# A change to a kernel

A Trainium2 kernel in raw Bass. Each change is traced through the code before it is run; then its result is given, and at the end why.

## The inputs

From the reference program:

~~~python
D_MODEL = 1024
BATCH = 1
SEQ = 128
DEPTH = 1
DEC_BATCH = 1
DEC_SEQ = 2048
PAST_LEN = 256
GRID_W = 64
MIX_WIDTH = D_MODEL
POOL_WINDOWS = (2, 4, 8, 16)
POOL_WIDTH = MIX_WIDTH // 4
POOL_GROUP = POOL_WIDTH // len(POOL_WINDOWS)
ATTN_WIDTH = MIX_WIDTH - POOL_WIDTH
N_HEADS = 6
HEAD_DIM = ATTN_WIDTH // (2 * N_HEADS)
V_DIM = 2 * HEAD_DIM
IN_WIDTH = POOL_WIDTH + 3 * ATTN_WIDTH
N_EXPERTS = 16
CAPACITY_FACTOR = 2
D_EXPERT = D_MODEL
ROPE_BASE = 10000.0
EPS = 1e-6
Q_BLOCK = 128
kernel_name = "hybrid_pool_diffattn_ec_moe_diffusion_step"
_drawn_inputs = setup_inputs
def setup_inputs(seed: int = 0) -> dict:
    key = jax.random.key(seed)
    ks = jax.random.split(key, 32)
    f32 = jnp.float32
    nrm = lambda k, shape, s: jax.random.normal(k, shape, f32) * s
    D = D_MODEL
    return {
        "x_prompt": nrm(ks[0], (BATCH, SEQ, D), 1.0),
        "x_sample": nrm(ks[1], (DEC_BATCH, DEC_SEQ, D), 1.0),
        "cache_k": nrm(ks[2], (DEC_BATCH, DEPTH, PAST_LEN, N_HEADS, 2, HEAD_DIM), 1.0),
        "cache_v": nrm(ks[3], (DEC_BATCH, DEPTH, PAST_LEN, N_HEADS, V_DIM), 1.0),
        "c": nrm(ks[4], (DEC_BATCH, D), 1.0),
        "c_ctx": nrm(ks[5], (D,), 1.0),
        "norm1_g": 1.0 + nrm(ks[6], (DEPTH, D), 0.02),
        "norm2_g": 1.0 + nrm(ks[7], (DEPTH, D), 0.02),
        "w_ada": nrm(ks[8], (DEPTH, D, 6 * D), 0.5 * D ** -0.5),
        "b_ada": nrm(ks[9], (DEPTH, 6 * D), 0.02),
        "w_in": nrm(ks[10], (DEPTH, D, IN_WIDTH), D ** -0.5),
        "q_norm_g": 1.0 + nrm(ks[11], (DEPTH, HEAD_DIM), 0.02),
        "k_norm_g": 1.0 + nrm(ks[12], (DEPTH, HEAD_DIM), 0.02),
        "lambda_q1": nrm(ks[13], (DEPTH, HEAD_DIM), 0.1),
        "lambda_k1": nrm(ks[14], (DEPTH, HEAD_DIM), 0.1),
        "lambda_q2": nrm(ks[15], (DEPTH, HEAD_DIM), 0.1),
        "lambda_k2": nrm(ks[16], (DEPTH, HEAD_DIM), 0.1),
        "subln_g": 1.0 + nrm(ks[17], (DEPTH, V_DIM), 0.02),
        "w_pool": nrm(ks[18], (DEPTH, len(POOL_WINDOWS), POOL_GROUP, POOL_GROUP), POOL_GROUP ** -0.5),
        "pool_scale": 1.0 + nrm(ks[19], (DEPTH, POOL_WIDTH), 0.1),
        "w_out": nrm(ks[20], (DEPTH, MIX_WIDTH, D), MIX_WIDTH ** -0.5),
        "w_router": nrm(ks[21], (DEPTH, D, N_EXPERTS), D ** -0.5),
        "w_gate": nrm(ks[22], (DEPTH, N_EXPERTS, D, D_EXPERT), D ** -0.5),
        "w_up": nrm(ks[23], (DEPTH, N_EXPERTS, D, D_EXPERT), D ** -0.5),
        "w_down": nrm(ks[24], (DEPTH, N_EXPERTS, D_EXPERT, D), D_EXPERT ** -0.5),
    }
def setup_inputs(seed=0):
    import zlib
    import numpy as np
    out = dict(_drawn_inputs(seed))
    spreads = {}
    factors = {'cache_k': 6.348,
     'cache_v': 5.296,
     'norm1_g': 2.875,
     'norm2_g': 8.0,
     'q_norm_g': 8.0,
     'k_norm_g': 3.16,
     'lambda_q1': 8.0,
     'lambda_k1': 8.0,
     'lambda_q2': 8.0,
     'lambda_k2': 8.0,
     'subln_g': 8.0,
     'pool_scale': 4.328}
    for name, (base, spread) in spreads.items():
        noise = np.random.default_rng([zlib.crc32(name.encode()), seed]).standard_normal(out[name].shape)
        drawn = base * np.exp(spread * noise) if base else spread * noise
        out[name] = __import__('jax').numpy.asarray(drawn.astype(out[name].dtype))
    for name, factor in factors.items():
        out[name] = (out[name] * factor).astype(out[name].dtype)
    return out
~~~

## The kernel

This version passes the check below. Parts that the changes do not touch are left out, as marked.

~~~python
from contextlib import ExitStack
import numpy as np
import concourse.bass as bass
from concourse import mybir
F32 = mybir.dt.float32
F32R = mybir.dt.float32r
BF16 = mybir.dt.bfloat16
U32 = mybir.dt.uint32
ALU = mybir.AluOpType
ACT = mybir.ActivationFunctionType
AX = mybir.AxisListType.X
P = 128
D = 1024
KD = D // P
T = 2048
TP = 128
NS = T // P
NT = NS + 1
PAST = 256
NPAST = PAST // P
H = 6
HD = 64
POOL = 256
WINDOWS = (2, 4, 8, 16)
KEYS = PAST + T
GRID_W = 64
EPS = 1e-6
LAMBDA_INIT = 0.2
NE = 16
CAP = 2 * T // NE
CAPP = 2 * TP // NE
SLOTS = CAPP + CAP
PAD = 8
MODS = 6 * D
def clear_semaphores(nc, sems):
    with nc.Block() as block:
        @block.gpsimd
        def _(pool):
            for s in sems:
                pool.sem_clear(s)
def clear_spent(pool, sems):
    for s in sems:
        pool.sem_clear(s)
class Bag:
    pass
class Slot:
    def __init__(self, h, i, j=None, odd=0, first=None):
        self.h, self.j, self.odd, self.first = h, j, odd, first
        self.i = i if j is None else first + 2 * j + odd
        ref = i if j is None else first + odd
        self.par = parity(h, ref)
        self.prev_par = 1 - self.par if ref or h >= 2 else 0
        self.zero = j is None and i == 0
        self.front, self.back, self.qkv, self.kq = kinds(h, ref)
def parity(h, i):
    return (max(h, 1) - 1 + i) % 2
def kinds(h, i):
    front = None if h < 1 or h > H else ("prompt" if i == NS else "sample")
    if i:
        back = None if h < 1 or h > H else "sample"
    else:
        back = "prompt" if h >= 2 else None
    return front, back, h < H, (h < H if i else 1 <= h <= H)
def previous(s):
    if s.j is not None:
        return Slot(s.h, None, s.j, s.odd - 1, s.first)
    if s.i:
        return Slot(s.h, s.i - 1)
    return Slot(s.h - 1, NS) if s.h else None
def late(s):
    return s.h == H and not s.zero
def all_steps():
    return [(h, i) for h in range(H + 1) for i in range(NT)] + [(H + 1, 0)]
class Event:
    def __init__(self, sem, per, par=None, sync=None):
        self.sem, self.par, self.sync = sem, par, sync
        self.per, self.start, total = {}, {}, 0
        for step in all_steps():
            n = per(*step, *kinds(*step))
            if par is not None and parity(*step) != par:
                n = 0
            self.start[step], self.per[step] = total, n
            total += n
        self.total = total
    def before(self, s):
        if s.j is None:
            return self.start[(s.h, s.i)]
        base = self.start[(s.h, s.first + s.odd)]
        pair = self.per[(s.h, s.first)] + self.per[(s.h, s.first + 1)]
        return base + pair * s.j if pair else base
    def wait(self, eng, s, k=0):
        value = self.before(s) + k
        if isinstance(value, int):
            if value > 0:
                eng.wait_ge(self.sem, value)
        else:
            assert self.start[(s.h, s.first + s.odd)] + k > 0
            eng.wait_ge(self.sem, value)
            if self.sync and eng is self.sync[0]:
                eng.sem_inc(self.sync[1], 1)
PIECES_FROM, PIECES = 3, 12
PIECE = KD * 3 * P // PIECES
def run_steps(eng, h, body):
    first = PIECES_FROM + (2 if h <= 1 else 0)
    for i in range(first):
        body(Slot(h, i))
    with eng.Fori(0, (NS - 1 - first) // 2) as j:
        for odd in range(2):
            body(Slot(h, None, j, odd, first))
    for i in range(NS - 1, NT):
        body(Slot(h, i))
def stage_heads(nc, g, io, outs, held):
    GROUPS = ((0, 1024), (1024, KEYS))
    LAST_GROUPS = ((0, 1024), (1024, 2048), (2048, KEYS))
    BLOCKS = KEYS // P
    TGROUPS = [[0, 1]] + [list(range(b, b + 4)) for b in range(2, BLOCKS, 4)]
    ACT_COPIES = 4
    W3 = 3 * P
    sems = []
    with ExitStack() as ctx:
        def sb(name, shape, dt=F32):
            return ctx.enter_context(nc.sbuf_tensor(name, shape, dt))
        def lent(name, width):
            with nc.sbuf_tensor(name, [P, width], F32) as x:
                return x[:]
        def sem(name):
            sems.append(held.enter_context(nc.semaphore(name)))
            return sems[-1]
# ... lines 129 to 162 left out
        on = sb("on", [P, P])
# ... lines 164 to 222 left out
        ps_s = ctx.enter_context(nc.psum_tensor("ps_s", [P, 5 * 512], F32))
        ps_t = ctx.enter_context(nc.psum_tensor("ps_t", [P, 2, 512], F32))
        ps_m = ctx.enter_context(nc.psum_tensor("ps_m", [P, 512], F32))
# ... lines 226 to 280 left out
        spent, g.spent = g.spent, sems
        block = ctx.enter_context(nc.Block())
# ... lines 283 to 286 left out
        def pieces(s):
            return (s.j is not None or PIECES_FROM <= s.i < NS - 1) and 1 <= s.h < H - 1
# ... lines 289 to 307 left out
        @block.sync
        def _(sp):
# ... lines 310 to 312 left out
            def load_queries(t, prior):
                if t.front == "sample":
                    s_ready.wait(sp, prior, 0)
                    if t.j is None and t.i < 2:
# ... lines 317 to 428 left out
            def first_pass(s):
# ... lines 430 to 437 left out
                if p is not None and p.kq:
# ... lines 439 to 448 left out
            def load_half(t, prior):
                if prior is not None:
# ... lines 451 to 461 left out
            def body(s):
# ... lines 463 to 467 left out
                if s.j is not None:
# ... lines 469 to 473 left out
                if t.h == H and 1 < t.i < NS if t.j is None else t.h == H:
# ... lines 475 to 480 left out
                elif p.back:
                    save_out(p)
                if s.j is None and s.i < 3 and s.h + 1 < H:
# ... lines 484 to 496 left out
                if s.h == H - 1 and s.j is None and s.i == 2:
# ... lines 498 to 520 left out
        @block.tensor
        def _(pe):
            def scores(s, c):
# ... lines 524 to 535 left out
                for n, (lo, hi) in enumerate(groups_of(s)):
                    if c == 1 and s.front == "sample":
                        exp_done.wait(pe, s, n + 1)
                    elif s.front == "sample" and not s.zero:
# ... lines 540 to 549 left out
                    for first, last in parts_of:
# ... lines 551 to 554 left out
                        elif first > lo and c == 0 and s.back == "prompt":
# ... lines 556 to 564 left out
            def turn(s, n):
# ... lines 566 to 568 left out
                if s.j is None and s.i == 2 and n == 0 and s.h < H:
# ... lines 570 to 575 left out
                elif n >= 2:
# ... lines 577 to 582 left out
            def weighted(s, n):
# ... lines 584 to 589 left out
                if n == 0:
                    qk_copied.wait(pe, s)
                    v_copied.wait(pe, s)
                    mod2_done.wait(pe, s, 1 if late(s) and (s.j is not None or s.i < NS) else 0)
# ... lines 594 to 608 left out
            def project(s, ks):
                if ks[0] == 0:
# ... lines 611 to 619 left out
                    if free is not None:
# ... lines 621 to 719 left out
            def mix_pool(n):
# ... lines 721 to 725 left out
                elif n >= 6 and n % 2:
# ... lines 727 to 765 left out
            def late_body(s):
# ... lines 767 to 771 left out
                if s.j is not None or s.i < NS:
# ... lines 773 to 793 left out
            def body(s):
# ... lines 795 to 818 left out
                if not ahead and s.h == H and (s.j is not None or s.i < NS):
# ... lines 820 to 824 left out
                elif s.back:
# ... lines 826 to 828 left out
                if s.j is None and s.i == 1 and s.h < H:
# ... lines 830 to 845 left out
        @block.scalar
        def _(act):
            def copy_turned(s, n):
                aT_ready.wait(act, s, n + 1)
                if s.h == 1 and s.j is None and s.i == 1 and n == 0:
# ... lines 851 to 896 left out
            def copy_projected(s):
# ... lines 898 to 901 left out
                if s.j is None and s.i == NS:
# ... lines 903 to 943 left out
            def high_pooled(n):
# ... lines 945 to 949 left out
                elif n and not in_cat_b(n):
# ... lines 951 to 975 left out
            def late_body(s):
# ... lines 977 to 980 left out
                if s.j is not None or s.i < NS:
# ... lines 982 to 989 left out
            def body(s):
# ... lines 991 to 1010 left out
                if s.j is None and s.i == 1 and s.h < H:
# ... lines 1012 to 1016 left out
                if s.h == H - 1 and s.j is None and s.i == NS - 1:
# ... lines 1018 to 1023 left out
                if s.j is None and s.i == 1 and s.h < H:
# ... lines 1025 to 1046 left out
        @block.gpsimd
        def _(pool):
# ... lines 1049 to 1052 left out
            def rotate(s):
# ... lines 1054 to 1056 left out
                elif s.h == 1 and s.zero:
# ... lines 1058 to 1090 left out
            def body(s):
                if s.h == H - 1 and s.j is None and s.i == 2:
                    qkv_ready.wait(pool, s)
                    nc.gpsimd.memset(w_lent[:, 4096:6144], 0.0).then_inc(blk_zero, 1)
                if s.h == H - 1 and s.j is None and s.i == NS - 1:
# ... lines 1096 to 1125 left out
        @block.vector
        def _(dve):
# ... lines 1128 to 1343 left out
            def late_body(s):
# ... lines 1345 to 1371 left out
                if s.j is None and s.i == NS:
# ... lines 1373 to 1385 left out
            def body(s):
# ... lines 1387 to 1432 left out
                if s.j is None and s.i == 1 and s.h < H:
# ... lines 1434 to 1486 left out
def stage_output(nc, g, io, outs, held):
    LOOP_FROM, LOOP_PAIRS = 3, 6
    sems = []
    with ExitStack() as ctx:
        def sb(name, shape, dt=F32):
            return ctx.enter_context(nc.sbuf_tensor(name, shape, dt))
        def sem(name):
            sems.append(held.enter_context(nc.semaphore(name)))
            return sems[-1]
# ... lines 1496 to 1514 left out
        ps_y = ctx.enter_context(nc.psum_tensor("ps_y", [P, 2, 2, 512], F32))
        ps_t = ctx.enter_context(nc.psum_tensor("o_ps_t", [P, 2, 512], F32))
        ps_l = ctx.enter_context(nc.psum_tensor("ps_l", [P, 512], F32))
# ... lines 1518 to 1537 left out
        spent, g.spent = g.spent, sems
        block = ctx.enter_context(nc.Block())
        @block.sync
        def _(sp):
            def hold(sem_, value):
                wait_positive(sp, sem_, value)
                if not isinstance(value, int):
                    sp.sem_inc(passed, 1)
            def tile_of(t):
                return bass.ds(t, 1)
            def load(t, par, prompt, before):
                hold(y_ready, t - 1)
                sp.dma_start(cat[:, par].bitcast(F32).rearrange("p k l c -> p (k l c)"),
                             g.cat[tile_of(t)].rearrange("o p k l c -> (o p) (k l c)")).then_inc(cat_in[par], 16)
                hold(x1_done, t - 1)
                src = io["x_prompt"][0] if prompt else io["x_sample"][0].rearrange("(t p) d -> t p d", p=P)[
                    tile_of(t)].rearrange("o p d -> (o p) d")
                sp.dma_start(xt[:, par, :], src).then_inc(x_in[par], 16)
            def store(t, par, prompt, before):
                hold(x1_done, t + 1)
                dst = outs["y_prompt"][0] if prompt else outs["y_sample"][0].rearrange("(t p) d -> t p d", p=P)[
                    tile_of(t)].rearrange("o p d -> (o p) d")
                sp.dma_start(dst, x1[:, par, :]).then_inc(x1_saved[par], 16)
                hold(h2_done, t + 1)
                sp.dma_start(g.h2.rearrange("(t p) d -> t p d", p=P)[tile_of(t)].rearrange("o p d -> (o p) d"),
                             h2[:, par, :]).then_inc(h2_saved[par], 16)
            def body(t, par, prompt, before):
                if isinstance(t, int):
                    if t + 1 < NT:
                        load(t + 1, 1 - par, int(t + 1 == NS), (t + 1) // 2)
                else:
                    load(t + 1, 1 - par, 0, None)
                store(t, par, prompt, before)
            for k in range(KD):
                sp.dma_start(w_raw[:, k, :], io["w_out"][0, k * P:k * P + P, :]).then_inc(wraw_in[k], 16)
                if k == 0:
                    load(0, 0, 0, 0)
            for b in range(2):
                for n, at in enumerate((2, 3, 4)):
                    sp.dma_start(rows[:, b, n, :], g.mod[b, at * D:at * D + D].partition_broadcast(P)).then_inc(rows_in, 16)
            sp.dma_start(g2[:], io["norm2_g"][0].partition_broadcast(P)).then_inc(rows_in, 16)
            sp.dma_start(w_router[:], io["w_router"][0].rearrange("(k p) e -> p k e", p=P)).then_inc(router_in, 16)
            run_tiles(sp, body)
            for q in range(2):
                sp.wait_ge(x1_saved[q], 16 * ((NT + 1 - q) // 2))
                sp.wait_ge(h2_saved[q], 16 * ((NT + 1 - q) // 2))
        @block.tensor
        def _(pe):
            def turn(t, par):
                wait_positive(pe, h2_done, t + 1)
                wait_positive(pe, h2T_done, 2 * t)
                for half in range(2):
                    for k in range(4 * half, 4 * half + 4):
                        mm = nc.tensor.transpose(ps_t[:, half, (k % 4) * P:(k % 4) * P + P], h2[:, par, k * P:k * P + P],
                                                 g.ident[:])
                    mm.then_inc(h2T_ready, 1)
            def logits(t, par):
                if isinstance(t, int) and t == 0:
                    pe.wait_ge(router_in, 16)
                wait_positive(pe, h2T_done, 2 * t + 2)
                wait_positive(pe, lexp_done, t)
                wait_positive(pe, lmax_done, t)
                for k in range(KD):
                    mm = nc.tensor.matmul(ps_l[:, 0:NE], h2T[:, k, :], w_router[:, k, :], start=(k == 0),
                                          stop=(k == KD - 1))
                mm.then_inc(logits_ready, 1)
            def body(t, par, prompt, before):
                wait_positive(pe, cat_in[par], 16 * before + 16)
                wait_positive(pe, gated, 2 * t - 2)
                for k in range(KD):
                    if isinstance(t, int) and t == 0:
                        pe.wait_ge(whi, k + 1)
                        pe.wait_ge(wlo, k + 1)
                    for a, b in ((0, 0), (0, 1), (1, 0)):
                        for half in range(2):
                            mm = nc.tensor.matmul(ps_y[:, par, half, :], cat[:, par, k, a, :],
                                                  w[:, b, k, 512 * half:512 * half + 512],
                                                  start=(k == 0 and a + b == 0), stop=(k == KD - 1 and a == 1))
                    if k == 6 and not (isinstance(t, int) and t == 0):
                        turn(t - 1, 1 - par)
                mm.then_inc(y_ready, 1)
                if not (isinstance(t, int) and t == 0):
                    logits(t - 1, 1 - par)
            run_tiles(pe, body)
            turn(NT - 1, 0)
            logits(NT - 1, 0)
        @block.vector
        def _(dve):
# ... lines 1626 to 1669 left out
        @block.scalar
        def _(act):
            for k in range(KD):
                act.wait_ge(wraw_in[k], 16)
                nc.scalar.copy(w[:, 0, k, :], w_raw[:, k, :]).then_inc(whi, 1)
            def exponentials(t):
                wait_positive(act, nmax_done, t + 1)
                wait_positive(act, aff_done, t)
                nc.scalar.activation(lexp[:], ps_l[:, 0:NE], ACT.Exp, bias=nmax[:], accum_out=lsum[:]).then_inc(lexp_done, 1)
            def copies(t):
                wait_positive(act, logits_ready, t)
                for half in range(2):
                    wait_positive(act, h2T_ready, 2 * t + half + 1)
                    nc.scalar.copy(h2T[:, 4 * half:4 * half + 4, :],
                                   ps_t[:, half, :].rearrange("p (k c) -> p k c", c=P)).then_inc(h2T_done, 1)
            def body(t, par, prompt, before):
                if not (isinstance(t, int) and t == 0):
                    copies(t - 1)
                    exponentials(t - 1)
                wait_positive(act, x1_done, t + 1)
                wait_positive(act, ss_done, t)
                wait_positive(act, ms_done, t)
                nc.scalar.activation(junk[:], x1[:, par, :], ACT.Square, accum_out=ss[:, par:par + 1]).then_inc(ss_done, 1)
            run_tiles(act, body)
            copies(NT - 1)
            exponentials(NT - 1)
        @block.gpsimd
        def _(pool):
            def body(t, par, prompt, before):
                wait_positive(pool, ms_done, t + 1)
                wait_positive(pool, scaled, t - 1)
                nc.gpsimd.tensor_tensor(rinv[:, par:par + 1], ms[:, par:par + 1], g.nhalf[:, 0:1],
                                        ALU.pow).then_inc(rinv_done, 1)
            clear_spent(pool, spent)
            run_tiles(pool, body)
def stage_select(nc, g, held):
    ROUNDS, STEPS = 10, 8
    sems = []
    with ExitStack() as ctx:
        def sb(name, shape, dt=F32):
            return ctx.enter_context(nc.sbuf_tensor(name, shape, dt))
        def sem(name):
            sems.append(held.enter_context(nc.semaphore(name)))
            return sems[-1]
# ... lines 1714 to 1735 left out
        ps_c = ctx.enter_context(nc.psum_tensor("ps_c", [P, 512], F32))
        ps_r = ctx.enter_context(nc.psum_tensor("ps_r", [P, NS, NE], F32))
        pad_r = ctx.enter_context(nc.psum_tensor("pad_r", [P, 256], F32))
        ps_rp = ctx.enter_context(nc.psum_tensor("ps_rp", [P, 512], F32))
        ps_w = ctx.enter_context(nc.psum_tensor("ps_w", [P, 4, 512], F32))
# ... lines 1741 to 1745 left out
        spent, g.spent = g.spent, sems
        block = ctx.enter_context(nc.Block())
        def over_tiles(x, n):
            return x.rearrange("p (o e) -> p o e", o=1).broadcast_to([P, n, NE])
        @block.gpsimd
        def _(pool):
            nc.gpsimd.iota(lane[:], [[1, P]], base=P, channel_multiplier=-1).then_inc(made_lanes, 1)
            nc.gpsimd.iota(offset[:, 0:1], [[0, 1]], base=0, channel_multiplier=1).then_inc(made_lanes, 1)
            for n, value in enumerate((1.0, float(RATIO))):
                nc.gpsimd.memset(ones[:, n, :], value).then_inc(set_up, 1)
            pool.wait_ge(set_up, 2)
            for n in range(2):
                nc.gpsimd.affine_select(out=tri[:, n, :], in_=ones[:, n, :], compare_op=ALU.is_gt, fill=0.0, base=0,
                                        pattern=[[1, P]], channel_multiplier=-1).then_inc(tri_made, 1)
            nc.gpsimd.iota(g.slots[:], [[1, CAP]], base=1, channel_multiplier=0,
                           allow_small_or_imprecise_dtypes=True).then_inc(iotas, 1)
            nc.gpsimd.iota(g.vals[:, :, :, 0], [[0, NT], [0, NE]], base=0, channel_multiplier=1,
                           allow_small_or_imprecise_dtypes=True).then_inc(iotas, 1)
            nc.gpsimd.iota(g.vals[:, :, :, 1], [[1, NT], [0, NE]], base=0, channel_multiplier=0,
                           allow_small_or_imprecise_dtypes=True).then_inc(iotas, 1)
            nc.gpsimd.memset(g.tile_off[:], 0.0).then_inc(iotas, 1)
            pool.wait_ge(iotas, 4)
            nc.gpsimd.memset(g.tile_off[:, 0:1], float(T)).then_inc(iotas, 1)
            clear_spent(pool, spent)
        @block.vector
        def _(dve):
# ... lines 1772 to 1853 left out
        @block.scalar
        def _(act):
            for n in (0, 2, 4):
                act.wait_ge(turned, n + 1)
                src = ps_w[:, n, :] if n < 4 else ps_rp[:, 0:P]
                nc.scalar.copy(affT[:, 512 * n:min(512 * n + 512, NT * P)], src).then_inc(turned_s, 1)
        @block.tensor
        def _(pe):
            wide_done, masks_done, sel_done = g.sel_steps
            def count():
                for t in range(NS):
                    nc.tensor.matmul(ps_c[:, 0:NE], ones[:, 0, :], mask[:, t, :], start=(t == 0), stop=(t == NS - 1))
                return nc.tensor.matmul(ps_c[:, NE:2 * NE], ones[:, 1, :], mask[:, NS, :], start=True, stop=True)
            def turn(n):
                pe.wait_ge(spread, n // 2 + 1 if n < 4 else 2)
                for t in range(4 * n, min(4 * n + 4, NT)):
                    at = (t % 4) * P
                    mm = nc.tensor.transpose(ps_w[:, n, at:at + P] if n < 4 else ps_rp[:, 0:P],
                                             wide[:, t].rearrange("p k e -> p (k e)"), g.ident[:])
                mm.then_inc(turned, 1)
            def rank(m, unit):
                nc.tensor.matmul(ps_r[:], tri[:, 0, :], m[:, 0:NS, :], start=True, stop=False, skip_group_check=True)
                for t in range(NS - 1):
                    later = m[:, t:t + 1, :].broadcast_to([P, NS - 1 - t, NE])
                    nc.tensor.matmul(ps_r[:, t + 1:NS, :], ones[:, 0, :], later, start=False, stop=(t == NS - 2),
                                     skip_group_check=True)
                return nc.tensor.matmul(ps_rp[:, 0:NE], tri[:, unit, :], m[:, NS, :], start=True, stop=True)
            for n in range(5):
                turn(n)
            pe.wait_ge(set_up, 2)
            for r in range(ROUNDS):
                pe.wait_ge(tried, r + 1)
                nc.tensor.matmul(ps_c[:, 0:2], same[:], ind[:], start=True, stop=True).then_inc(judged, 1)
            pe.wait_ge(step, wide_done)
            for n in range(2):
                mm = nc.tensor.transpose(ps_c[:, P * n + P:P * n + 2 * P], wide[:, n].rearrange("p k e -> p (k e)"), g.ident[:])
            mm.then_inc(th_ready, 1)
            pe.wait_ge(step, masks_done)
            count().then_inc(counted, 1)
            pe.wait_ge(tri_made, 2)
            rank(equal, 1).then_inc(ranks, 1)
            pe.wait_ge(step, sel_done)
            rank(sel, 0).then_inc(ranks, 1)
def stage_experts(nc, g, io, outs):
    SLABS = 12
    RAW, RING = 4, 3
    TILES = ((0, P), (CAPP, P), (CAPP + P, P))
    sems = []
    with ExitStack() as ctx:
        def sb(name, shape, dt=F32):
            return ctx.enter_context(nc.sbuf_tensor(name, shape, dt))
        def sem(name):
            sems.append(ctx.enter_context(nc.semaphore(name)))
            return sems[-1]
        raw = sb("e_raw", [P, RAW, 2048])
        w = sb("e_w", [P, RING, 2, 2048], F32R)
        hot = sb("hot", [P, NS, CAP], BF16)
        hot_p = sb("hot_p", [P, CAPP], BF16)
        vcur = sb("vcur", [P, NT, 5], BF16)
        found = sb("found", [P, 3, 5])
        gsum = sb("gsum", [P, 3])
        g_next = sb("g_next", [P, 3])
        g_cur = sb("g_cur", [P, 3])
        i_next = sb("i_next", [P, 3], U32)
        i_cur = sb("i_cur", [P, 3], U32)
        xg = sb("xg", [P, 2, D])
        h2p = sb("h2_prompt", [P, D])
        hot_all = sb("hot_all", [P, NE, CAPP])
        xTp = sb("xT_prompt", [P, NE, 2, KD, CAPP], F32R)
        xT = sb("xT", [P, 2, KD, SLOTS], F32R)
        sg_ = sb("silu_g", [P, 2, SLOTS])
        h32 = sb("e_h32", [P, 2, SLOTS])
        hid = sb("hid", [P, 2, KD, SLOTS], F32R)
        yT = sb("e_yT", [P, 2, 2, SLOTS])
        y = sb("e_y", [P, 3, D])
        gate2 = sb("gate2", [P, 2, D])
        ps_gu = ctx.enter_context(nc.psum_tensor("ps_gu", [P, 4, 512], F32))
        ps_d = ctx.enter_context(nc.psum_tensor("ps_d", [P, 3, 512], F32))
        ps_x = ctx.enter_context(nc.psum_tensor("ps_x", [P, 512], F32))
        raw_in = [sem(f"raw_in{q}") for q in range(RAW)]
        w_hi, w_lo, slab_done = sem("e_whi"), sem("e_wlo"), sem("slab_done")
        gate2_in = sem("gate2_in")
        moved, hot_done, listed, found_done, idx_done, gs1, gs2 = (
            sem(n) for n in ("e_moved", "hot_done", "listed", "found_done", "idx_done", "gs1", "gs2"))
        gathered, xT_ready, xT_hi, xT_lo = sem("gathered"), sem("exT_ready"), sem("exT_hi"), sem("exT_lo")
        h2p_in, hot_all_done, xT_placed = sem("h2p_in"), sem("hot_all_done"), sem("exT_placed")
        xTp_ready, xTp_hi, xTp_lo = sem("xTp_ready"), sem("xTp_hi"), sem("xTp_lo")
        silu_done, h32_done, hid_hi, hid_lo = (sem(n) for n in ("silu_done", "eh32_done", "hid_hi", "hid_lo"))
        yT_ready, yT_copied, yT_turned = sem("yT_ready"), sem("yT_copied"), sem("yT_turned")
        y_done, added = sem("y_done"), sem("added")
        passed, found_set = sem("e_passed"), sem("found_set")
        PAIRS = KD // 2
        def turned_at(e, p):
            bank = ps_gu[:, p, :] if isinstance(e, int) and e == 0 else ps_x[:]
            return bank.rearrange("p (k c) -> p k c", k=2)
        def picked_at(p):
            bank = ps_d[:, p, :] if p < 3 else ps_x[:]
            return bank.rearrange("p (k e c) -> p k e c", k=2, e=NE)
        def run_experts(eng, body):
            body(0, False, True)
            with eng.Fori(0, NE - 2) as j:
                body(j + 1, True, True)
# ... lines 1956 to 1962 stand in the diff
            sp.dma_start(h2p[:], g.h2[NS * P:NT * P, :]).then_inc(h2p_in, 16)
            sp.dma_start(gate2[:, 0, :], g.mod[0, 5 * D:6 * D].partition_broadcast(P)).then_inc(gate2_in, 16)
            sp.dma_start(gate2[:, 1, :], g.mod[1, 5 * D:6 * D].partition_broadcast(P)).then_inc(gate2_in, 16)
            def body(e, before, more):
                for s in range(SLABS):
                    n = SLABS * e + s
                    wait_positive(sp, w_lo, n - RAW + 1)
                    if not isinstance(e, int):
                        sp.sem_inc(passed, 1)
                    name, q = ("w_down", s - 8) if s >= 8 else ("w_gate" if s % 2 == 0 else "w_up", s // 2)
                    src = io[name][0].rearrange("e (k p) n -> e p k n", p=P)
                    src = src[bass.ds(e, 1), :, :, 256 * q:256 * q + 256]
                    dst = raw[:, s % RAW, :].rearrange("p (k n) -> p k n", n=256)
                    sp.dma_start(dst, src.rearrange("o p k n -> (o p) k n")).then_inc(raw_in[s % RAW], 16)
            run_experts(sp, body)
        @block.gpsimd
        def _(pool):
            def hold(sem_, value):
                wait_positive(pool, sem_, value)
                if not isinstance(value, int):
                    pool.sem_inc(passed, 1)
            def gather(e):
                hold(idx_done, e + 1)
                hold(xT_ready, PAIRS * e)
                for n in range(2):
# ... lines 1988 to 1998 stand in the diff
                                                 y[0:rows, n, :], None, compute_op=ALU.add).then_inc(added, 16)
# ... lines 2000 to 2009 stand in the diff
            def make_list(e):
                wait_positive(pe, hot_done, 3 * e + 3)
                wait_positive(pe, xT_lo, PAIRS * e)
                for half in range(2):
                    for t in range(NS):
                        nc.tensor.matmul(ps_x[:, 5 + 5 * half:10 + 5 * half], hot[:, t, half * P:half * P + P],
                                         vcur[:, t, :], start=(t == 0), stop=(t == NS - 1))
                nc.tensor.matmul(ps_x[0:CAPP, 0:5], hot_p[:], vcur[:, NS, :], start=True, stop=True).then_inc(listed, 1)
            def pick(p):
                if p == 0:
                    pe.wait_ge(h2p_in, 16)
                    pe.wait_ge(hot_all_done, 1)
                if p == 3:
                    pe.wait_ge(found_done, 2)
                for m in range(2):
                    at = (2 * p + m) * P
                    mm = nc.tensor.matmul(picked_at(p)[:, m], h2p[:, at:at + P], hot_all[:], start=True, stop=True)
                mm.then_inc(xTp_ready, 1)
            def turn(e, p):
                if p == 0:
                    wait_positive(pe, gathered, 32 * e + 32)
                    wait_positive(pe, found_done, 2 * e + 2)
                bank = turned_at(e, p)
                wait_positive(pe, xT_lo, 0 if isinstance(e, int) and e == 0 else PAIRS * e + p)
                for m in range(2):
                    at = (2 * p + m) * P
                    for n in range(2):
                        mm = nc.tensor.transpose(bank[:, m, n * P:n * P + P], xg[:, n, at:at + P], g.ident[:])
                mm.then_inc(xT_ready, 1)
            def turn_back(e, d):
                wait_positive(pe, yT_copied, 8 * e + 2 * d + 2)
                if d % 2 == 0:
                    wait_positive(pe, y_done, 6 * e + 3 * (d // 2))
                for f in range(2):
                    at = ((2 * d + f) % 4) * P
                    for m, (c0, wd) in enumerate(TILES):
                        mm = nc.tensor.transpose(ps_d[:, m, at:at + P], yT[:, d % 2, f, c0:c0 + wd], g.ident[:])
                mm.then_inc(yT_turned, 1)
            def body(e, before, more):
                for s in range(8):
                    wait_positive(pe, w_lo, SLABS * e + s + 1)
                    q = s // 2
                    if s == 0:
                        wait_positive(pe, xT_lo, PAIRS * e + PAIRS)
                        wait_positive(pe, xT_placed, e + 1)
                    if s < 2:
                        wait_positive(pe, yT_copied, 8 * e - 2 + 2 * s if before else 0)
                    wait_positive(pe, (silu_done, h32_done)[s % 2], 4 * e + q)
                    for f in range(2):
                        for k in range(KD):
                            for a, b in ((0, 0), (0, 1), (1, 0)):
                                mm = nc.tensor.matmul(ps_gu[:, 2 * (s % 2) + f, 0:SLOTS],
                                                      w_view(s, a)[:, k, f * P:f * P + P], xT[:, b, k, :],
                                                      start=(k == 0 and a + b == 0), stop=(k == KD - 1 and a == 1))
                    mm.then_inc(slab_done, 1)
                    if s == 0 and before:
                        turn_back(e - 1, 3)
                    if s == 4 and more:
                        make_list(e + 1)
                for s in range(8, SLABS):
                    d = s - 8
                    wait_positive(pe, w_lo, SLABS * e + s + 1)
                    if d < 2:
                        wait_positive(pe, (silu_done, h32_done)[d], 4 * e + 4)
                    else:
                        wait_positive(pe, yT_copied, 8 * e + 2 * d - 2)
                    def down(f, ks):
                        for k in ks:
                            for a, b in ((0, 0), (0, 1), (1, 0)):
                                mm = nc.tensor.matmul(ps_gu[:, 2 * (d % 2) + f, 0:SLOTS],
                                                      w_view(s, a)[:, k, f * P:f * P + P], hid[:, b, k, :],
                                                      start=(k == 0 and a + b == 0), stop=(k == KD - 1 and a == 1))
                        if ks[-1] == KD - 1:
                            mm.then_inc(yT_ready, 1)
                    if d == 0:
                        wait_positive(pe, hid_lo, 4 * e + 3)
                        down(0, range(6))
                        down(1, range(6))
                        wait_positive(pe, hid_lo, 4 * e + 4)
                        rest = range(6, KD)
                    else:
                        rest = range(KD)
# ... lines 2092 to 2099 stand in the diff
            make_list(0)
            for p in range(PAIRS):
                pick(p)
            for p in range(PAIRS):
                turn(0, p)
            pe.wait_ge(xTp_lo, PAIRS)
            run_experts(pe, body)
        def wait_read(eng, e, s):
            if s < 0:
                e, s = e - 1, s + SLABS
            if s >= 8:
                wait_positive(eng, yT_ready, 8 * e + 2 * (s - 8) + 2)
            else:
                wait_positive(eng, slab_done, 8 * e + s + 1)
        @block.scalar
        def _(act):
            def split(e, s, more):
                if s >= SLABS:
                    if not more:
                        return
                    e, s = e + 1, s - SLABS
                wait_positive(act, raw_in[s % RAW], 16 * (3 * e + s // RAW + 1))
                if not (isinstance(e, int) and e == 0 and s < RING):
                    wait_read(act, e, s - RING)
                nc.scalar.copy(w[:, s % RING, 0, :], raw[:, s % RAW, :]).then_inc(w_hi, 1)
            def picked(p):
                act.wait_ge(xTp_ready, p + 1)
                nc.scalar.copy(xTp[:, :, 0, 2 * p:2 * p + 2, :].rearrange("p e k c -> p k e c"), picked_at(p)
                               ).then_inc(xTp_hi, 1)
            def place_prompt(e):
                if isinstance(e, int) and e == 0:
                    act.wait_ge(xTp_lo, PAIRS)
                wait_positive(act, slab_done, 8 * e)
                src = xTp[:, bass.ds(e, 1)].rearrange("p o a k c -> p (o a) k c")
                nc.scalar.copy(xT[:, :, :, 0:CAPP], src).then_inc(xT_placed, 1)
            def turned(e, p):
                wait_positive(act, xT_ready, PAIRS * e + p + 1)
                nc.scalar.copy(xT[:, 0, 2 * p:2 * p + 2, CAPP:], turned_at(e, p)).then_inc(xT_hi, 1)
            def body(e, before, more):
                for s in range(SLABS):
                    split(e, s + 2, more)
                    if s < 8:
                        q = s // 2
                        if s % 2 == 0:
                            wait_positive(act, slab_done, 8 * e + s + 1)
                            wait_positive(act, h32_done, 4 * e + q)
                            nc.scalar.activation(sg_[:], ps_gu[:, 0:2, 0:SLOTS], ACT.Silu).then_inc(silu_done, 1)
                        else:
                            wait_positive(act, h32_done, 4 * e + q + 1)
                            nc.scalar.copy(hid[:, 0, 2 * q:2 * q + 2, :], h32[:]).then_inc(hid_hi, 1)
                    else:
                        d = s - 8
                        wait_positive(act, yT_turned, 4 * e + d - 1)
                        for f in range(2):
                            wait_positive(act, yT_ready, 8 * e + 2 * d + f + 1)
                            nc.scalar.copy(yT[:, d % 2, f, :], ps_gu[:, 2 * (d % 2) + f, 0:SLOTS]).then_inc(yT_copied, 1)
                            if more and f == 0:
                                turned(e + 1, d)
                        if more and d == 0:
                            place_prompt(e + 1)
            for p in range(PAIRS):
                picked(p)
            for s in range(2):
                split(0, s, True)
            place_prompt(0)
            for p in range(PAIRS):
                turned(0, p)
            run_experts(act, body)
        @block.vector
        def _(dve):
            def one_hot(e):
                wait_positive(dve, listed, e)
                at = g.place[:, :, bass.ds(e, 1)]
                nc.vector.tensor_tensor(hot[:], g.slots[:].rearrange("p (o c) -> p o c", o=1).broadcast_to([P, NS, CAP]),
                                        at[:, 0:NS].broadcast_to([P, NS, CAP]), ALU.is_equal).then_inc(hot_done, 1)
                nc.vector.tensor_tensor(hot_p[:], g.slots[:, 0:CAPP],
                                        at[:, NS].broadcast_to([P, CAPP]), ALU.is_equal).then_inc(hot_done, 1)
                nc.vector.tensor_copy(vcur[:], g.vals[:, :, bass.ds(e, 1), :].rearrange("p t o c -> p t (o c)")
                                      ).then_inc(hot_done, 1)
            def read_list(e):
# ... lines 2180 to 2184 left out
                wait_positive(dve, gathered, 32 * e)
# ... lines 2186 to 2191 left out
            def move_list(e):
                wait_positive(dve, added, 48 * e)
# ... lines 2194 to 2197 left out
            def split(e, s, more):
                if s >= SLABS:
                    if not more:
# ... lines 2201 to 2217 left out
            def result(e, half):
                wait_positive(dve, yT_turned, 4 * e + 2 * half + 2)
                wait_positive(dve, moved, 2 * e + 2)
                for m in range(3):
                    rows = CAPP if m == 0 else P
                    sl = slice(512 * half, 512 * half + 512)
                    nc.vector.scalar_tensor_tensor(y[0:rows, m, sl], ps_d[0:rows, m, :], g_cur[0:rows, m:m + 1],
                                                   gate2[0:rows, int(m == 0), sl], ALU.mult, ALU.mult).then_inc(y_done, 1)
            def body(e, before, more):
                for s in range(SLABS):
                    split(e, s + 2, more)
                    if s == 1 and before:
                        result(e - 1, 1)
                    if s == 2 and more:
                        one_hot(e + 1)
                    if s == 5:
                        move_list(e)
                        if more:
# ... lines 2236 to 2245 left out
                    if s >= 8 and more:
                        turned(e + 1, s - 8)
                if not more:
# ... lines 2249 to 2264 left out
def build(nc, io, outs, stop=None):
# ... lines 2266 to 2271 left out
    with ExitStack() as ctx:
        def sb(name, shape, dt=F32):
            return ctx.enter_context(nc.sbuf_tensor(name, shape, dt))
        g.ident = sb("ident", [P, P])
        g.nhalf = sb("nhalf", [P, 4])
        g.consts = ctx.enter_context(nc.semaphore("consts"))
# ... lines 2278 to 2321 left out
def kernel(**inputs):
# ... lines 2323 to 2332 left out
    return tuple(r.results[0][name] for name, _ in _OUTS)
~~~

## The check

Each version is built for the chip and then run in the instruction-level simulator with its race detector on. The run must end, and the outputs must be finite and agree with the reference within bounds. A version can fail by a data race, a semaphore race, a deadlock, NaN or inf, wrong values, a read of memory that it has not written, or a refusal by the build. The simulator fills memory that was never written with NaN and refuses most reads of bytes that still belong to an earlier tile.

## Change 1, to the kernel above

~~~diff
--- before.py
+++ after.py
@@ -1956,7 +1956,7 @@
             body(NE - 1, True, False)
         def w_view(s, part):
             return w[:, s % RING, part, :].rearrange("p (k n) -> p k n", n=256)
-        ctx.callback(clear_semaphores, nc, sems)
+        ctx.callback(clear_semaphores, nc, [gathered, added])
         block = ctx.enter_context(nc.Block())
         @block.sync
         def _(sp):
@@ -1988,11 +1988,16 @@
                     nc.gpsimd.indirect_dma_start(xg[:, n, :], None, g.h2,
                                                  bass.IndirectOffsetOnAxis(i_next[:, n + 1:n + 2], 0)
                                                  ).then_inc(gathered, 16)
-            def scatter(e):
-                hold(y_done, 6 * e + 6)
+            def scatter(e, more):
+                if more:
+                    hold(y_done, 6 * e + 6)
                 hold(moved, 2 * e + 2)
                 hold(added, 48 * e)
+                if not more:
+                    pool.drain()
                 for n in range(3):
+                    if not more:
+                        hold(y_done, 6 * e + 4 + n)
                     rows = CAPP if n == 0 else P
                     dst = outs["y_prompt"][0] if n == 0 else outs["y_sample"][0]
                     nc.gpsimd.indirect_dma_start(dst, bass.IndirectOffsetOnAxis(i_cur[0:rows, n:n + 1], 0),
@@ -2000,10 +2005,11 @@
             def body(e, before, more):
                 if more:
                     gather(e + 1)
-                scatter(e)
+                scatter(e, more)
             gather(0)
             clear_spent(pool, g.spent)
             run_experts(pool, body)
+            clear_spent(pool, [x for x in sems if x is not added and x is not gathered])
             pool.wait_ge(added, 48 * NE)
         @block.tensor
         def _(pe):
@@ -2092,8 +2098,10 @@
                     down(0, rest)
                     if more:
                         turn(e + 1, d)
+                    elif d == 3:
+                        turn_back(e, 2)
                     down(1, rest)
-                    if d:
+                    if d and (more or d < 3):
                         turn_back(e, d - 1)
                 if not more:
                     turn_back(e, 3)
~~~

### Trace

1. Hunks in order.
 - Hunk 1: the exit callback clears only `gathered` and `added` instead of all of `sems`.
 - Hunk 2: `scatter(e, more)`. For the last expert the single hold on `y_done` at 6e+6 is replaced by a Pool drain and one hold per tile at 6e+4+n. Buffers: `y`, `i_cur`, the two outputs.
 - Hunk 3: `body` passes `more`. After `run_experts`, Pool clears every stage semaphore except `added` and `gathered`, then waits for `added`.
 - Hunk 4: on PE, for the last expert at d == 3, `turn_back(e, 2)` moves from after `down(1, rest)` to before it. Touched: `ps_d`, `yT`, `ps_gu` banks 2 and 3, `yT_turned`.

2. Hunk 1, exit order. `ctx.callback(...)` is registered before `ctx.enter_context(nc.Block())`, so the stack leaves the block first and runs the clears in a later block. `gathered` and `added` are quiet by then: Pool ends with `pool.wait_ge(added, 48 * NE)` = 768 = 16 experts x 3 scatters x 16. `gathered` totals 16 x 32 = 512, and PE waits for 32·15+32 = 512. Between the two lists every member of `sems` is cleared once. The identity tests work because `sem` returns the same object that it appended. Closed.

3. Hunk 2, counts. `result(e, half)` increments `y_done` once per m, m = 0, 1, 2. For e = 15, half 0 gives 91, 92, 93 and half 1 gives 94, 95, 96. The new holds are 90+4+n: n=0 at 94, n=1 at 95, n=2 at 96. At 94 both halves of `y[:, 0]` are written, at 95 those of `y[:, 1]`, at 96 those of `y[:, 2]`. The Trainium skill states that the VectorE queue is strict FIFO, and all these increments come from that one engine, so no value can be met by another tile. The DVE tail after `if not more:` is left out; the diff does not alter it, and the printed `result` gives this order.

4. Is a tile written while its scatter reads it? After 94 DVE still writes `y[0:rows, 1, 512:]` and `y[0:rows, 2, 512:]`; scatter 0 reads `y[0:rows, 0, :]`. After 95 only `y[:, 2]` is being written. The bytes are disjoint. No later expert writes `y`.

5. Middle trip, e = j+1 = 7: `more` is True, so `hold(y_done, 48)`, `hold(moved, 16)`, `hold(added, 336)` come as before and there is no drain. First trip, e = 0: `hold(y_done, 6)`. Last: `hold(moved, 32)` covers `i_cur`, and `hold(added, 720)` keeps the accumulates of expert 14 ahead of those of expert 15. Those holds come before the loop, so all three last scatters are behind them. The skill warns that accumulating DMAs on the same bytes lose writes. The three of one expert go to `y_prompt` for n = 0 and to `y_sample` for n = 1, 2, whose tokens are different slots of one expert. They were already unordered among themselves with the same index lists, and starting them apart does not remove a wait between them.

6. Can the drain block for ever? It follows `hold(moved, 32)` and `hold(added, 720)`. Pool's own earlier instructions are gathers and scatters. It waits on no later instruction, and the scatters of expert 14 have landed. Closed.

7. Hunk 4, PE order for e = 15.
 - d=0: down(0), down(1).
 - d=1: down(0), down(1), `turn_back(15, 0)`, making `yT_turned` 61.
 - d=2: down(0), down(1), `turn_back(15, 1)`, 62.
 - d=3: down(0), `turn_back(15, 2)`, 63, down(1); the guard `d and (more or d < 3)` is false, so it is not repeated.
 - After the loop: `turn_back(15, 3)`, 64.
 The total of 64 and the meaning of each value are unchanged.

8. Can the earlier `turn_back(15, 2)` deadlock? It waits for `yT_copied` at 120+6 = 126 and for `y_done` at 93. For 126, ACT at d=2 waits for `yT_turned` 61 and `yT_ready` 125 and 126, all issued by PE before d=3. For 93, DVE's `result(15, 0)` needs `yT_turned` 62 (issued at the end of d=2) and `moved` 32. Could DVE first stand on something from down(1) of d=3? `split` for s=8 and s=9 handles slabs 10 and 11, whose `wait_read` is on slabs 7 and 8: `slab_done` 128 and `yT_ready` 122. For s = 10, 11 it returns, as `not more`. `turned` is not run. The exact line calling `result(e, 0)` is left out; nothing printed in DVE's path needs `yT_ready` 128. ACT at d=3 waits for `yT_turned` 62 and `yT_ready` 127, then 128; none stands behind turn_back(2). No cycle.

9. PSUM and SBUF for the move. `turn_back(15, 2)` writes `ps_d` columns 0 to 255 in three banks; the `y_done` 93 wait puts `result(15, 0)`, which reads those banks, before it. It reads `yT[:, 0]`; ACT at d=3 writes `yT[:, 1]`. Down groups use `ps_gu[:, 2]` and `ps_gu[:, 3]`; the first is closed with stop at k=7 before the transposes, and the second starts after them. ACT may read bank 2 while PE writes `ps_d` or bank 3: different banks. The final `turn_back(15, 3)` writes columns 256 to 511, and `result(15, 1)` reads after `yT_turned` 64. Closed.

10. Hunk 3 is the real danger: does any wait or increment on a cleared semaphore run beside the clear? Pool's last gate is `y_done` 96. Behind it stands DVE's `yT_turned` 64, which PE's last matmul increments. So every PE wait, being earlier in PE's program, has passed. PE's last wait is `yT_copied` 128, which is ACT's last increment, so all ACT waits have passed too.

11. SP: its last wait is `w_lo` at 191−4+1 = 188, followed by the DMA of slab 191 into `raw_in[3]`. ACT waits for `raw_in[3]` at 16·(45+2+1) = 768, the full total; other queues reach 768 likewise through slabs 188 to 190. That split leads to `w_hi`, `w_lo` 192 and PE's wait at slab 11. SP's `sem_inc(passed, 1)` calls are in the loop, before those DMAs in its program, and nobody waits on `passed`. Pool's own `passed` increments precede its clears in its program.

12. Final increments one by one. `slab_done` 128 is waited for by `wait_read`; `silu_done` and `h32_done` 64 by PE; `hid_lo` 64 by PE; `xT_lo` 64 and `xT_placed` 16 by PE; `hot_done` 48 and `found_done` 32 by PE; `idx_done` and `moved` 32 by Pool; `h2p_in`, `hot_all_done`, `xTp_lo` by PE; `xT_ready`, `xTp_ready` and `yT_ready` by ACT. `listed`, `gs1`, `gs2`, `found_set`, `gate2_in`, `w_hi`, `xT_hi`, `xTp_hi` and `hid_hi` have DVE waits wholly or partly in left-out lines; nothing printed shows one after the last `result`. `y_done` itself: PE's last wait is 93, before 96, and Pool has met 96 before clearing.

13. Scatters still in flight at the clears increment only `added`, which is excluded. A `gathered` completion cannot meet the clears either. The list is therefore the right split.

14. Weighing. The riskiest new access is Pool's clear inside the running block; `hold(y_done, 6 * e + 4 + n)` with n = 2, i.e. 96, closes it through `yT_turned` 64 and `yT_copied` 128. Next is the earlier `turn_back(e, 2)`, closed by `y_done` 93 depending only on work up to d=2. The residue is the unprinted DVE tail. No printed line yields a fault; the forecast is a pass.

Verdict before the run: it passes the check (chance of passing: 82 in 100).

### Result

The version passed the check. It also gave the right result on a Trainium2 chip.

## Why change 1 passed

A near version failed with a semaphore race:

~~~text
SemaphoreRace: Pool (I-18725) drains, which waits for semaphore $186  to reach 512, the software DGE's count for the DMAs it queued on it, but the semaphore is at 0 after being decremented or cleared by Pool (I-18705) without a dma_reset: on hardware Pool is still waiting (dma_reset the semaphore before clearing it).
~~~

From that version to this one:

~~~diff
--- before.py
+++ after.py
@@ -33,4 +33,10 @@
 PAD = 8
 MODS = 6 * D
+def clear_semaphores(nc, sems):
+    with nc.Block() as block:
+        @block.gpsimd
+        def _(pool):
+            for s in sems:
+                pool.sem_clear(s)
 def clear_spent(pool, sems):
     for s in sems:
@@ -1951,4 +1957,5 @@
         def w_view(s, part):
             return w[:, s % RING, part, :].rearrange("p (k n) -> p k n", n=256)
+        ctx.callback(clear_semaphores, nc, [gathered, added])
         block = ctx.enter_context(nc.Block())
         @block.sync
@@ -1987,4 +1994,6 @@
                 hold(moved, 2 * e + 2)
                 hold(added, 48 * e)
+                if not more:
+                    pool.drain()
                 for n in range(3):
                     if not more:
@@ -2001,10 +2010,6 @@
             clear_spent(pool, g.spent)
             run_experts(pool, body)
-            for x in sems:
-                if x is not added:
-                    pool.sem_clear(x)
-            pool.drain()
+            clear_spent(pool, [x for x in sems if x is not added and x is not gathered])
             pool.wait_ge(added, 48 * NE)
-            pool.sem_clear(added)
         @block.tensor
         def _(pe):
~~~

The easiest place to break is the retirement of the semaphores that the software DGE counts on.

In the near version, Pool cleared every semaphore except `added`, then ran `pool.drain()`. The message says that drain I-18725 waits for $186 to reach 512, the software DGE's count for its queued DMAs, after clear I-18705 set it to 0 without a dma_reset. $186 is `gathered`: 16 experts x 2 gathers x 16 = 512, while `added` totals 768 and was not yet cleared. In the order of `sems`, 19 more clears and then the drain follow the clear of `gathered`, which matches the distance of 20 from I-18705 to I-18725. The deciding rule comes from the message: a `pool.drain()` also waits for the counts of queued software-DGE DMAs, so clearing one first without a dma_reset can leave it waiting on hardware.

This version drains inside `if not more:`, before the last three scatters, when `gathered` and `added` are uncleared. The tail then clears only `[x for x in sems if x is not added and x is not gathered]`. `ctx.callback(clear_semaphores, nc, [gathered, added])` clears these two after the block, behind `pool.wait_ge(added, 48 * NE)`. No printed `pool.drain()` call in this stage follows a clear of either.

The other risk, clearing the rest inside the block, is held by the wait for `y_done` 96, which stands behind `yT_turned` 64 and `yT_copied` 128.

The trace in hindsight. The forecast was right. Steps 2, 10 and 13 carried it: the split of the clears and the gate at `y_done` 96. None states that a drain waits for the software DGE's counts, so the rule the near version broke was met but not named.
Step 6 is false in "Pool's own earlier instructions are gathers and scatters": `clear_spent(pool, g.spent)` also precedes the drain.
Step 8 is false in "none stands behind turn_back(2)": `yT_ready` 128 comes from `down(1, rest)` at d=3, which now follows `turn_back(15, 2)` on PE. There is still no cycle, because that `turn_back` waits only for `yT_copied` 126 and `y_done` 93.
Step 12 is false in "`idx_done` and `moved` 32 by Pool": Pool's last `idx_done` hold is `e + 1` = 16; only `moved` is 32.
Steps 3, 8 and 12 rested partly on left-out DVE lines. The result settles for this run the doubts on the DVE tail, the earlier `turn_back(e, 2)` and the in-block clears.

To carry over. When a change moves semaphore clears to a stage's end on Pool, list the semaphores that its software-DGE DMAs increment and check that no Pool drain that still waits for the software DGE's count on one follows a clear of it without a dma_reset.
